# A change to a kernel

A Trainium2 kernel in raw Bass. Each change is traced through the code before it is run; then its result is given, and at the end why.

## The inputs

From the reference program:

~~~python
D_MODEL = 1024
BATCH = 1
SEQ = 512
DEPTH = 2
GRID_W = 64
CTX_LEN = 256
EPS = 1e-6
NEG_INF = -1e30
MIX_WIDTH = D_MODEL
A_GROUPS = 4
A_CHUNK = 128
A_WIDTH = MIX_WIDTH // 2
A_GDIM = A_WIDTH // A_GROUPS
B_HEADS = 8
B_WIDTH = MIX_WIDTH - A_WIDTH
B_HDIM = B_WIDTH // B_HEADS
NA_ROWS = 8
NA_COLS = 16
NA_QCB = NA_COLS
NA_KCB = 2 * NA_COLS
C_HEADS = 16
C_KV_HEADS = 4
C_HDIM = D_MODEL // C_HEADS
C_QBLOCK = 128
ROPE_THETA = 10000.0
D_FF = 2816
CONV_W = 3
N_EVEN = (DEPTH + 1) // 2
N_ODD = DEPTH // 2
IN_AB = 2 * A_WIDTH + 3 * B_WIDTH
IN_C = (C_HEADS + 2 * C_KV_HEADS) * C_HDIM
HEAD_DIM = 64
MLA_HEADS = 6
MLA_NOPE = 64
MLA_ROPE = 32
MLA_V = 64
MLA_QK = MLA_NOPE + MLA_ROPE
Q_LORA = 256
KV_LORA = 128
SWA_HEADS = 6
SWA_KV_HEADS = 2
SWA_GROUP = SWA_HEADS // SWA_KV_HEADS
WINDOW = 128
SB_HEADS = 4
BLOCK = 128
NUM_BUCKETS = 32
MAX_DISTANCE = 128
MLA_WIDTH = MLA_HEADS * MLA_V
SWA_WIDTH = SWA_HEADS * HEAD_DIM
SB_WIDTH = SB_HEADS * HEAD_DIM
def setup_inputs(seed=0):
    out = dict(first_inputs(seed))
    for name, value in second_inputs(seed + 1).items():
        if name != "x":
            out[name + "_2"] = value
    return out
def setup_inputs(seed=0):
    import zlib
    import numpy as np
    out = dict(_drawn_inputs(seed))
    spreads = {}
    factors = {'a_b_s': 2.946,
     'a_v_g': 5.291,
     'b_rpb': 5.953,
     'c_q_g': 8.0,
     'c_k_g': 8.0,
     'conv_b': 5.393,
     'q_a_norm_2': 8.0,
     'mla_q_norm_2': 8.0,
     'mla_k_norm_2': 8.0,
     'swa_q_norm_2': 7.894,
     'swa_k_norm_2': 8.0,
     'sinks_2': 200.0,
     'rel_bias_2': 2.862}
    for name, (base, spread) in spreads.items():
        noise = np.random.default_rng([zlib.crc32(name.encode()), seed]).standard_normal(out[name].shape)
        drawn = base * np.exp(spread * noise) if base else spread * noise
        out[name] = __import__('jax').numpy.asarray(drawn.astype(out[name].dtype))
    for name, factor in factors.items():
        out[name] = (out[name] * factor).astype(out[name].dtype)
    return out
~~~

## The kernel

This version passes the check below. Parts that the changes do not touch are left out, as marked.

~~~python
from contextlib import ExitStack
import itertools
import numpy as np
import concourse.bass as bass
from concourse import mybir
F32 = mybir.dt.float32
F32R = mybir.dt.float32r
I32 = mybir.dt.int32
ALU = mybir.AluOpType
ACT = mybir.ActivationFunctionType
AX_X = mybir.AxisListType.X
P = 128
D = 1024
KT = D // P
TX = 512
TC = 256
# ... lines 17 to 19 left out
GRP = NF // 2
BANK = 512
CH = 1024
RAW = 6
# ... lines 24 to 29 left out
GRID = 64
# ... lines 31 to 49 left out
        self.K, self.sem = K, K.sem
# ... lines 51 to 62 left out
    def at(self, name, n=0):
        return self.base.get(name, 0) + n
# ... lines 65 to 72 left out
    def slot(self, T, i, n=None):
        w = 1024 if T == T0 else 512
        s = i % self.ring(T)
        return self.K.pf[:, s * w:s * w + (T if n is None else n)]
# ... lines 77 to 99 left out
        K = self.K
# ... lines 101 to 109 left out
        K, c = self.K, self.c_next
        pe.wait_ge(K.sem["w_hi"], c + 1)
# ... lines 112 to 123 left out
def up_chunk(K, w, col, used, n=P):
# ... lines 125 to 127 left out
def load_chunk(K, sp, c, n=0, src=None):
    if c < K.loaded or c >= len(K.chunks):
        return
    K.loaded = c + 1
    own, a, b, _ = K.chunks[c]
# ... lines 133 to 137 left out
def split_hi(K, act, c, n=0):
    if c >= len(K.chunks) or c in K.combined:
        return
    _, a, b, _ = K.chunks[c]
    act.wait_ge(K.sem[f"raw_in{c % RAW}"], 16 * (c // RAW + 1) + n * (16 * LC // RAW))
    if c >= HL:
        act.wait_ge(K.sem["out_ready"], K.chunks[c - HL][3] + n * LT)
    act.activation(K.whi[:, c % HL, 0:a * b], K.raw[:, c % RAW, 0:a * b], ACT.Copy).then_inc(K.sem["w_hi"], 1)
def split_lo(K, pool, c, n=0):
    if c >= len(K.chunks) or c in K.combined:
        return
    _, a, b, _ = K.chunks[c]
    pool.wait_ge(K.sem["w_hi"], c + 1 + n * LC)
    pool.tensor_tensor(K.wlo[:, c % HL, 0:a * b], K.raw[:, c % RAW, 0:a * b],
                       K.whi[:, c % HL, 0:a * b].bitcast(F32), ALU.subtract).then_inc(K.sem["w_lo"], 1)
def chunk_ops(K, pe, c, n=0):
    pe.wait_ge(K.sem["w_lo"], c + 1 + n * LC)
    _, a, b, _ = K.chunks[c]
    return [w[:, c % HL, 0:a * b].rearrange("p (a b) -> p a b", a=a) for w in (K.whi, K.wlo)]
def three(pe, out, lhs, rhs, first, last):
    (lh, ll), (rh, rl) = lhs, rhs
    pe.matmul(out, lh, rh, start=first, stop=False)
    pe.matmul(out, lh, rl, start=False, stop=False)
    return pe.matmul(out, ll, rh, start=False, stop=last)
# ... lines 162 to 165 left out
        K = self.K
# ... lines 167 to 170 left out
        K = self.K
# ... lines 172 to 191 left out
        K = self.K
# ... lines 193 to 197 left out
        K = self.K
# ... lines 199 to 218 left out
        K = self.K
# ... lines 220 to 238 left out
class Ada:
    def __init__(self, K, tasks):
        self.K, self.tasks, self.t0, self.rows = K, tasks, K.ada_tasks, K.rows
        K.ada_tasks += len(tasks)
    def place(self, c):
        K = self.K
        return K.ada_raw[:, c % 2, :], K.sem[f"ada_in{c % 2}"], 16 * (c // 2 + 1)
    def load(self, sp, i, q, n=0):
        K, t = self.K, self.t0 + i
# ... lines 248 to 255 left out
        K, t = self.K, self.t0 + i
# ... lines 257 to 270 left out
        K, t = self.K, self.t0 + i
# ... lines 272 to 278 left out
    K = ph.K
# ... lines 280 to 285 left out
class Modulated(Phase):
    follower = None
# ... lines 288 to 291 left out
    def product(self, k):
        n = 2 if self.T == T0 else 3
        a = k % n * self.T
        return self.K.t2[:, :, :].rearrange("p a t -> p (a t)")[:, a:a + self.T]
# ... lines 296 to 298 left out
        K = self.K
# ... lines 300 to 304 left out
    def high(self, e):
        K = self.K
        for k in range(8):
            e.wait_ge(self.sem["xm_full"], self.at("xm_full", k + 1))
            for s, (a, w) in enumerate(parts(self.T)):
                shift = self.pre[s][1] + k
                ins = e.activation(self.put(K.xhi, k, a, w), self.like(self.product(k)[:, a:a + w]), ACT.Identity,
                                   bias=K.mod[:, shift:shift + 1])
            ins.then_inc(self.sem["xm_hi"], 1)
            if self.follower:
                e.activation(K.xf[:, k, :], self.product(k), ACT.Identity,
# ... lines 316 to 322 stand in the diff
                    e.wait_ge(self.sem["x_ready"], self.at("x_ready", i - n + 1))
                for s, (a, w) in enumerate(parts(T)):
                    ins = e.scalar_tensor_tensor(out=self.product(i)[:, a:a + w], in0=K.h[:, i, a:a + w],
# ... lines 326 to 333 stand in the diff
                    shift = self.pre[s][1] + k
                    ins = e.scalar_tensor_tensor(out=self.put(K.xlo, k, a, w), in0=self.like(self.product(k)[:, a:a + w]),
                                                 scalar=K.mod[:, shift:shift + 1],
                                                 in1=self.put(K.xhi, k, a, w).bitcast(F32), op0=ALU.add, op1=ALU.subtract)
                ins.then_inc(self.sem["x_ready"], 1)
class Norm(Modulated):
# ... lines 340 to 342 left out
        self.sums = self.norm_y + (pre is not None)
# ... lines 344 to 347 left out
        c.update(sq_ready=8 * self.sums, sq_used=7 * self.sums, r0_ready=self.sums)
# ... lines 349 to 358 left out
    def squares(self, act, n, src, ready):
        K, T = self.K, self.T
        for k in range(8):
# ... lines 362 to 364 left out
            act.activation(K.t1[:, k % 2, 0:T], src[:, k, 0:T], ACT.Square).then_inc(self.sem["sq_ready"], 1)
        act.wait_ge(self.sem["out_ready"], self.at("out_ready", n + 1))
# ... lines 367 to 369 left out
        K, T = self.K, self.T
# ... lines 371 to 376 left out
        K, T = self.K, self.T
# ... lines 378 to 390 left out
    def dve(self, e):
        K, T = self.K, self.T
# ... lines 393 to 406 left out
        if self.post is not None:
            for k in range(8):
                src = K.y[:, k, 0:T]
                self.y_read(e, k)
                if self.norm_y:
                    e.tensor_tensor(K.t2[:, k % 2, 0:T], src, K.rstd[:, 0:T], ALU.mult).then_inc(K.sem["dve_step"], 1)
# ... lines 413 to 424 left out
class FirstNorm(Norm):
# ... lines 426 to 430 left out
        c.update(first_used=8 * len(self.tasks), first_row=1, first_col=1)
        return c
    def sp(self, e):
        K, n = self.K, len(self.tasks)
# ... lines 435 to 445 left out
        K, n = self.K, len(self.tasks)
# ... lines 447 to 464 left out
    def act(self, e):
        K, n = self.K, len(self.tasks)
# ... lines 467 to 470 left out
        e.activation(K.ada_raw[0:64 * n, 0, 0:BANK], K.pf[0:64 * n, 2 * BANK:3 * BANK],
                     ACT.Copy).then_inc(self.sem["first_row"], 1)
# ... lines 473 to 476 left out
        K = self.K
# ... lines 478 to 491 left out
class Squares:
    def begin(self, kind, adds):
        self.kind, self.added, self.done, self.split_after, self.adds = kind, 0, 0, [], adds
        self.order = {7: (None, 7), 6: (6, 7, None), 5: (5, 6, None, 7)}[adds]
# ... lines 496 to 501 left out
    def squared(self, e, k):
        K, n = self.K, 2 if self.T == T0 else 3
        if k < 0:
            return
        if k == 0:
            e.preload_act_table_set("abs_reciprocal_sqrt_and_small")
            e.wait_ge(self.sem["act_lo"], self.act_lo)
# ... lines 509 to 525 left out
    def pool(self, e):
        for k in range(self.added, self.adds):
# ... lines 528 to 535 stand in the diff
        def product(x, first, last):
            for a, w in parts(self.T):
                ins = e.matmul(self.total()[:, a:a + w], self.K.mean_d[:, :], x[:, a:a + w], start=first, stop=last)
            return ins
# ... lines 540 to 549 left out
    def first_root(self, e):
        K, T = self.K, self.T
        for k in range(self.done, 8):
            self.squared(e, k)
        e.wait_ge(self.sem[self.kind + "_total"], self.at(self.kind + "_total", 1))
# ... lines 555 to 562 stand in the diff
        super().__init__(K, T, post, pre)
        self.act_lo, self.ada_read, self.tile_done, out.norm = self.at("act_lo"), K.ada_tasks, self.y_read, self
# ... lines 565 to 567 left out
        c.update(sq_ready=8, sq_used=7, **self.kind_counts())
# ... lines 569 to 577 left out
    def product(self, k):
        return super().product(k) if self.T == T0 else self.scaled(k)
# ... lines 580 to 582 left out
        K, T = self.K, self.T
# ... lines 584 to 593 left out
        K, T = self.K, self.T
# ... lines 595 to 600 left out
        K = self.K
# ... lines 602 to 614 left out
        K, T = self.K, self.T
# ... lines 616 to 633 left out
class PreNorm(Squares, Modulated):
    def __init__(self, K, pre, before_fast=False):
# ... lines 636 to 638 left out
        self.tile_done, self.ada_read, self.act_lo = K.h_done, K.ada_tasks, self.at("act_lo")
        out.norm = self
    def counts(self):
        return dict(r0_ready=1, xm_full=8, xm_hi=8, x_ready=8, xf_ready=8 * self.before_fast, **self.kind_counts())
# ... lines 643 to 646 left out
    def product(self, k):
        return self.K.pf[:, (2 + k % 3) * BANK:(3 + k % 3) * BANK]
# ... lines 649 to 652 left out
    def act(self, e):
        self.first_root(e)
        self.high(e)
# ... lines 656 to 664 stand in the diff
        e.wait_ge(K.sem["dve_step"], K.step())
        e.scalar_tensor_tensor(out=tmp, in0=tmp, scalar=-0.5, in1=r, op0=ALU.mult, op1=ALU.mult).then_inc(K.sem["dve_step"], 1)
# ... lines 667 to 672 left out
        self.gate, self.factor = gate, factor
# ... lines 674 to 680 left out
class Proj(Phase):
    def __init__(self, K, T, w, jobs, x_wait=None, tasks=(), gate=None):
        self.lead = None
        self.T, self.x_wait, self.gate, self.norm, self.pool_first, self.table = T, x_wait, gate, None, None, None
# ... lines 685 to 688 left out
        for job in jobs:
            col, n, tok, _ = job
            own = tuple(range(c, c + (n // P if n > P else 1)))
# ... lines 692 to 695 left out
        self.c0 = len(K.chunks)
        for i, ((col, n, tok, _), t, own) in enumerate(self.products):
# ... lines 698 to 717 left out
        K, T = self.K, self.T
# ... lines 719 to 732 left out
                    ins.then_inc(self.sem["out_ready"], 1)
# ... lines 734 to 741 left out
    def first_wave(self, e):
        K = self.K
        own = self.products[0][2]
# ... lines 745 to 752 left out
    def pe(self, e):
        K, T = self.K, self.T
# ... lines 755 to 771 left out
                    ins.then_inc(self.sem["out_ready"], 1)
# ... lines 773 to 777 left out
        for i, ((_, n, _, _), tok, own) in list(enumerate(self.products))[pair:]:
            if i >= early:
                self.take(e, T, i)
            if tok is None:
                wh, wl = chunk_ops(K, e, own[0])
# ... lines 783 to 798 left out
            ins.then_inc(self.sem["out_ready"], 1)
# ... lines 800 to 809 left out
        for i, ((_, n, _, read), tok, own) in enumerate(self.products):
# ... lines 811 to 815 left out
                e.wait_ge(self.sem["out_ready"], self.at("out_ready", i + 1))
# ... lines 817 to 825 left out
                e.wait_ge(self.sem["out_ready"], self.at("out_ready", i + 1))
# ... lines 827 to 841 left out
                e.wait_ge(self.sem["out_ready"], self.at("out_ready", m + 1))
# ... lines 843 to 852 left out
class Ffn(Phase):
    def __init__(self, K, T, w_up, w_down, a_col, g_col, conv, tasks, gate=None):
        self.gate, self.norm = gate, None
# ... lines 856 to 858 left out
        self.c0 = len(K.chunks)
        out0 = self.base.get("out_ready", 0)
# ... lines 861 to 868 left out
        K.y_read = K.h_done = lambda e, k: e.wait_ge(self.free(T, self.down_tile(GRP, k)), self.is_read(T, self.down_tile(GRP, k)))
    def counts(self):
        c = self.ring_counts(self.T, 12 * GRP)
        c.update(tap=4 * GRP if self.conv is not None else 0, gate=2 * GRP, prod=2 * GRP, act_hi=2 * GRP,
                 act_lo=2 * GRP)
# ... lines 874 to 891 left out
    def run(self, e, body, mod=False):
# ... lines 893 to 896 left out
        for stop in (1 + n2, 1 + n2 + n1, end):
            count = (stop - first) // 2
# ... lines 899 to 912 left out
        K = self.K
# ... lines 914 to 944 left out
    def pe(self, e):
        K, T = self.K, self.T
        def body(e, j, n):
            if j < GRP:
# ... lines 949 to 962 left out
                                ins.then_inc(self.sem["out_ready"], 1)
                for q in range(4) if j > 0 else (2, 3):
                    i = self.up_tile(j, q)
                    self.take_n(e, i, n)
                    wh, wl = chunk_ops(K, e, self.up_chunk_of(j, q), n)
# ... lines 968 to 971 left out
                    ins.then_inc(self.sem["out_ready"], 1)
            if j > 0:
                e.wait_ge(self.sem["act_lo"], self.at("act_lo", 2 * j + n * 4))
# ... lines 975 to 991 left out
                    down(m, 1, second).then_inc(self.sem["out_ready"], 1)
        self.run(e, body)
    def act(self, e):
        K, T = self.K, self.T
        def body(e, j, n):
            for i in range(2) if j < GRP else ():
# ... lines 998 to 1000 left out
                    e.wait_ge(self.sem["out_ready"], self.at("out_ready", t + 1 + n * LT))
                    if j > 0:
                        e.wait_ge(self.sem["act_lo"], self.at("act_lo", 2 * (j - 1) + i + 1 + n * 4))
# ... lines 1004 to 1009 left out
                        e.activation(dst, self.slot(T, t), ACT.Silu).then_inc(self.sem["gate"], 1)
                if self.conv is not None:
                    e.wait_ge(self.free(T, t), self.is_read(T, t) + self.free_n(n))
                    e.activation(K.t2[:, i, 0:T], K.t2[:, i, 0:T], ACT.Silu).then_inc(self.sem["gate"], 1)
                e.wait_ge(self.sem["prod"], self.at("prod", 2 * j + i + 1 + n * 4))
                if j > 1:
                    e.wait_ge(self.sem["out_ready"], self.at("out_ready", self.down_tile(j - 1, 7) + 1 + n * LT))
                e.activation(K.ahi[:, j % 2, i, 0:T], K.t1[:, i, 0:T], ACT.Copy).then_inc(self.sem["act_hi"], 1)
# ... lines 1018 to 1024 left out
    def dve(self, e):
        K, T = self.K, self.T
        def body(e, j, n):
            ada = self.ada if self.has_ada(j) else None
            for i in range(2) if j < GRP else ():
                for q in (2 * i, 2 * i + 1):
# ... lines 1031 to 1045 left out
                    elif q % 2:
                        e.wait_ge(self.sem["gate"], self.at("gate", 2 * j + i + 1 + n * 4))
                        e.tensor_tensor(K.t1[:, i, 0:T], self.slot(T, t - 1), K.t2[:, i, 0:T], ALU.mult).then_inc(self.sem["prod"], 1)
                        e.wait_ge(self.sem["prod"], self.at("prod", 2 * j + i + 1 + n * 4))
# ... lines 1050 to 1055 left out
                e.wait_ge(self.sem["out_ready"], self.at("out_ready", t + 1 + n * LT))
# ... lines 1057 to 1077 left out
    def pool(self, e):
        K, T = self.K, self.T
        def body(e, j, n):
            for i in range(2) if j < GRP else ():
                for q in (2 * i, 2 * i + 1):
                    split_lo(K, e, self.up_chunk_of(j, q) + HL, n)
                if self.conv is not None:
                    e.wait_ge(self.sem["gate"], self.at("gate", 2 * j + i + 1 + n * 4))
                    e.tensor_tensor(K.t1[:, i, 0:T], K.t1[:, i, 0:T], K.t2[:, i, 0:T], ALU.mult).then_inc(self.sem["prod"], 1)
                e.wait_ge(self.sem["act_hi"], self.at("act_hi", 2 * j + i + 1 + n * 4))
                e.tensor_tensor(K.alo[:, j % 2, i, 0:T], K.t1[:, i, 0:T],
                                         K.ahi[:, j % 2, i, 0:T].bitcast(F32), ALU.subtract).then_inc(self.sem["act_lo"], 1)
            if j > 0 and not (j == GRP and self.norm):
                for q in range(2):
# ... lines 1092 to 1122 stand in the diff
    def since(self, e, name, count, n):
        e.wait_ge(self.sem[name], self.at(name, count) + n * self.TURN[name])
    def quarters(self, x, k):
        x = x[:, :, :].rearrange("p k t -> p (k t)").rearrange("p (s k t) -> p s k t", s=6, k=4)
        return x[:, 0:4:3, k, :] if k < 4 else x[:, 1:3, k - 4, :]
    def x_set(self, i):
        K, s = self.K, self.SETS[i]
# ... lines 1130 to 1135 left out
    def pair_chunks(self, p):
        c = self.up_chunk_of(p // 2, 2 * (p % 2))
        return c, c + 1
    def raw_there(self, e, c, n):
        e.wait_ge(self.sem[f"raw_in{c % RAW}"], 16 * (c // RAW + 1) + n * (16 * LC // RAW))
    def raw_half(self, p, row, k):
        return self.four(self.K.raw[:, self.pair_chunks(p)[row] % RAW, 512 * k:512 * k + 512])
# ... lines 1143 to 1149 stand in the diff
        return self.K.h[:, 4 * (s // 2):4 * (s // 2) + 4, TX + P * (s % 2):TX + P * (s % 2) + P]
    def part(self, p, i):
        if i in self.SUMMED:
# ... lines 1153 to 1169 stand in the diff
    def run(self, e, body):
        body(e, 0, 0)
        with e.Fori(0, 4) as n:
            body(e, 1, n)
            body(e, 2, n)
# ... lines 1175 to 1190 stand in the diff
            e.tensor_tensor(s2, s1, a11, ALU.subtract).then_inc(self.sem["f_sum"], 1)
        else:
            self.since(e, "f_sum", four + 3, n)
# ... lines 1194 to 1203 stand in the diff
        if i == 6:
            ins.then_inc(self.sem["w_hi"], 2)
        else:
            ins.then_inc(self.sem["f_hi"], 1)
    def low(self, e, p, i, n):
# ... lines 1209 to 1215 stand in the diff
        elif i in (1, 2):
            ins.then_inc(self.sem["f_dlo"], 1)
        else:
# ... lines 1219 to 1246 stand in the diff
        def product(p, i, n):
# ... lines 1248 to 1260 stand in the diff
                ins = three(e, self.bank(p, i), (hi[:, k, :], lo[:, k, :]), (xh[:, k, :], xl[:, k, :]),
                            k == 0, k == 3)
            ins.then_inc(self.sem["f_prod"], 1)
        def first_pair():
# ... lines 1265 to 1270 left out
            for k in range(8):
                e.wait_ge(self.sem["x_ready"], self.at("x_ready", k - 7))
                for q, (wh, wl) in enumerate(ws):
                    ins = three(e, self.slot(TX, q), (wh[:, k, :], wl[:, k, :]),
                                (self.quarters(K.xhi, k), self.quarters(K.xlo, k)), k == 0, k == 7)
                    if k == 7:
# ... lines 1277 to 1292 stand in the diff
                second_pair()
                return
# ... lines 1295 to 1326 left out
                down(m, 1, second).then_inc(self.sem["out_ready"], 1)
        self.run(e, body)
    def act(self, e):
        K = self.K
        def turned(i, count):
            e.wait_ge(self.sem["f_turn"], self.at("f_turn", count))
            hi = self.x_set(i)[0]
            e.activation(self.four(hi), self.turned(i), ACT.Copy).then_inc(self.sem["f_thi"], 1)
# ... lines 1335 to 1349 stand in the diff
            if more:
                self.high(e, p + 1, 0, n)
            rounded(p - 1, n)
            for i in range(1, 6) if more else ():
                self.high(e, p + 1, i, n)
# ... lines 1355 to 1371 stand in the diff
                    self.copied(e, p + 1, n)
                self.high(e, p, 6, n)
# ... lines 1374 to 1385 left out
    def dve(self, e):
        K = self.K
        def turn(i, a, b, after, op=ALU.subtract):
            if after:
                e.wait_ge(self.sem["f_turn"], self.at("f_turn", after))
            e.tensor_tensor(self.turned(i), a, b, op).then_inc(self.sem["f_turn"], 1)
        def turned_low(i, count):
            hi, lo = self.x_set(i)
            e.wait_ge(self.sem["f_thi"], self.at("f_thi", count))
            e.tensor_tensor(self.four(lo), self.turned(i), self.four(hi).bitcast(F32), ALU.subtract).then_inc(self.sem["f_tlo"], 1)
# ... lines 1396 to 1404 stand in the diff
                self.since(e, "f_comb", count + 1, n)
                self.since(e, "f_prod", self.done(p, 2), n)
                out, a, b = r5, s6, self.bank(p, 2)
            elif at == 3:
                self.since(e, "f_prod", self.done(p, 3), n)
                out, a, b = K.t2[:, i, 0:TC], first, self.bank(p, 3)
            elif at == 4:
                self.since(e, "f_prod", self.done(p, 4), n)
                out, a, b = s6, s6, self.bank(p, 4)
            elif at == 5:
                self.since(e, "f_comb", count + 2, n)
                out, a, b = self.bank(p, 4), r5, self.bank(p, 4)
            elif at == 6:
                self.since(e, "f_prod", self.done(p, 5), n)
                out, a, b = K.t2[:, i, TC:TX], r5, self.bank(p, 5)
            else:
                self.since(e, "f_comb", count + 4, n)
                self.since(e, "f_prod", self.done(p, 6), n)
                out, a, b = self.bank(p, 6), s6, self.bank(p, 6)
            e.tensor_tensor(out, a, b, ALU.add).then_inc(self.sem["f_comb"], 1)
# ... lines 1425 to 1437 stand in the diff
            e.wait_ge(self.sem["xf_ready"], self.at("xf_ready"))
            turn(2, b12, b11, 0)
# ... lines 1440 to 1464 stand in the diff
            for p in (2 * j, 2 * j + 1) if j < GRP else ():
                more = p + 1 < 2 * GRP
                if more:
                    self.sums(e, p + 1, n, 0)
# ... lines 1469 to 1474 left out
                comb(p, 3, n)
                if more:
                    self.low(e, p + 1, 2, n)
                for at in (4, 5, 6):
# ... lines 1479 to 1485 stand in the diff
    def pool(self, e):
        K = self.K
        def rounded(p, n):
            j, i = divmod(p, 2)
            self.since(e, "act_hi", p + 1, n)
            e.tensor_tensor(K.flo[:, j % 2, i, :], K.t1[:, i, 0:TX], K.fhi[:, j % 2, i, :].bitcast(F32),
                            ALU.subtract).then_inc(self.sem["act_lo"], 1)
        def rest(p, n):
            more = p + 1 < 2 * GRP
            if more:
                self.low(e, p + 1, 0, n)
            rounded(p - 1, n)
            for i in (3, 4, 5) if more else ():
# ... lines 1499 to 1510 stand in the diff
                for q in range(2) if p % 2 else ():
                    split_lo(K, e, self.down_chunk_of(j, q), n)
                rest(p, n)
# ... lines 1514 to 1521 left out
        return dict(var_ready=1, std_ready=1, v_ready=1)
    def dve(self, e):
        K = self.K
# ... lines 1525 to 1541 left out
        K = self.K
        e.wait_ge(self.sem["var_ready"], self.at("var_ready", 1))
        e.activation(K.bag[:, :, 1], K.bag[:, :, 1], ACT.Sqrt, bias=K.eps[:, 0:1]).then_inc(self.sem["std_ready"], 1)
class GmlpMix(Phase):
    def __init__(self, K, gated):
        self.gated = gated
# ... lines 1548 to 1550 left out
        c.update(ya_done=4)
        return c
    def dve(self, e):
        K = self.K
        nt = T0 // P
        for i in range(5):
            if i < 4:
                e.wait_ge(self.sem["out_ready"], self.at("out_ready", i + 1))
# ... lines 1559 to 1563 left out
            if i > 0:
                g = i - 1
                e.wait_ge(self.free(T0, g), self.is_read(T0, g))
                e.tensor_tensor(K.sT[:, g, :], K.sT[:, g, :], self.gated[g], ALU.mult).then_inc(self.sem["ya_done"], 1)
    def pe(self, e):
        K = self.K
# ... lines 1570 to 1576 left out
            ins.then_inc(self.sem["out_ready"], 1)
class Split(Phase):
    def __init__(self, K, srcs, T, ready, first=0):
# ... lines 1580 to 1584 left out
        K, T = self.K, self.T
# ... lines 1586 to 1589 left out
    def low(self, e):
        K, T = self.K, self.T
        for i, src in enumerate(self.srcs):
            e.wait_ge(self.sem["mix_hi"], self.at("mix_hi", i + 1))
            e.tensor_tensor(K.xlo[:, self.first + i, 0:T], src, K.xhi[:, self.first + i, 0:T].bitcast(F32),
                                     ALU.subtract).then_inc(self.sem["mix_lo"], 1)
# ... lines 1596 to 1602 left out
class Attn(Phase):
    def __init__(self, K, groups, bias=None, keep=None):
# ... lines 1605 to 1663 left out
        K, bias = self.K, self.bias
# ... lines 1665 to 1698 left out
    def pe(self, e):
        K, n = self.K, len(self.steps)
# ... lines 1701 to 1750 left out
        for s in range(n):
            chunks = self.cb[s + 1] - self.cb[s]
# ... lines 1753 to 1763 left out
    def act(self, e):
# ... lines 1765 to 1795 left out
        for s in range(1 - self.ns, n):
            u = s + self.ns - 1
            chunks = self.cb[s + 1] - self.cb[s] if s >= 0 else 0
# ... lines 1799 to 1812 left out
        K, n = self.K, len(self.steps)
# ... lines 1814 to 1878 left out
class HeadNorm(Phase):
    def __init__(self, K, T, tiles, start=None, chunks=()):
        self.T, self.tiles, self.start = T, tiles, start
        self.rq, self.rtmp = K.rq, K.rtmp
        self.order = []
# ... lines 1884 to 1886 left out
        self.place = {x: i for i, x in enumerate(self.order)}
        super().__init__(K)
        self.c0 = len(K.chunks)
        self.chunks = chunks
        for i, (w, col, n) in enumerate(chunks):
            up_chunk(K, w, col, self.base["out_ready"] + self.place["tile", i] + 1, n)
# ... lines 1893 to 1896 left out
        c.update(sq_ready=n, r0_ready=n, qn_ready=n, qc_ready=sum(t["rope"] is not None for t in self.tiles))
# ... lines 1898 to 1901 left out
    def pe(self, e):
        K, T = self.K, self.T
        for i, (kind, j) in enumerate(self.order):
# ... lines 1905 to 1909 left out
            if kind == "tile":
# ... lines 1911 to 1914 left out
                if self.chunks:
                    wh, wl = chunk_ops(K, e, self.c0 + j)
# ... lines 1917 to 1931 left out
            ins.then_inc(self.sem["out_ready"], 1)
    def first(self, e):
        K, T = self.K, self.T
# ... lines 1935 to 1945 left out
                    ins.then_inc(self.sem["out_ready"], 1)
    def act(self, e):
        K, T = self.K, self.T
        self.settled(e)
        e.wait_ge(self.sem["out_ready"], self.at("out_ready"))
# ... lines 1951 to 1954 left out
            e.wait_ge(self.sem["out_ready"], self.at("out_ready", i + 1))
# ... lines 1956 to 2010 left out
class GroupNorm(Phase):
# ... lines 2012 to 2029 left out
    def sums(self, e):
        e.wait_ge(self.sem["bias_ready"], self.at("bias_ready"))
        for i, g in enumerate((0, 0, 1)):
            e.wait_ge(self.sem["gn_sq"], self.at("gn_sq", i + 1))
            ins = e.matmul(self.total(g), self.K.ones[:, :], self.square(i), start=(i != 1), stop=(i > 0))
            if i > 0:
                ins.then_inc(self.sem["gn_col"], 1)
# ... lines 2037 to 2102 left out
class BiasTable(Phase):
# ... lines 2104 to 2126 left out
    def distances(self, e):
        K = self.K
        rel, own = K.t2[:, 0, 0:TX], K.t2[:, 1, 0:TX]
# ... lines 2130 to 2340 left out
class WindowNorm(Phase):
# ... lines 2342 to 2352 left out
    def place(self, j):
        return self.K.pf[:, (4 + j % 2) * BANK:(5 + j % 2) * BANK]
# ... lines 2355 to 2412 left out
class MixNorm(Phase):
# ... lines 2414 to 2429 left out
    def sums(self, e, g):
        if g > 0:
            e.wait_ge(self.sem["mix_read"], self.at("mix_read", g))
        span = self.span(g)
        for i in span:
            e.wait_ge(self.sem["mix_sq"], self.at("mix_sq", i + 1))
            ins = e.matmul(self.total(), self.K.ones[:, :], self.squares[i], start=(i == span[0]), stop=(i == span[-1]))
        ins.then_inc(self.sem["mix_total"], 1)
# ... lines 2438 to 2454 left out
    def high(self, e):
        for i in range(5):
            e.wait_ge(self.sem["mix_done"], self.at("mix_done", i + 1))
            e.activation(self.K.xhi[:, self.first[i], 0:TX], self.tiles[i], ACT.Copy).then_inc(self.sem["begun_hi"], 1)
    def low(self, e):
        for i in range(5):
            k = self.first[i]
            e.wait_ge(self.sem["begun_hi"], self.at("begun_hi", i + 1))
            e.tensor_tensor(self.K.xlo[:, k, 0:TX], self.tiles[i], self.K.xhi[:, k, 0:TX].bitcast(F32),
                            ALU.subtract).then_inc(self.sem["begun_lo"], 1)
    def ready(self, e):
        e.wait_ge(self.sem["begun_lo"], self.at("begun_lo", 5))
class LastNorm(Phase):
# ... lines 2468 to 2476 left out
    def sums(self, e):
        for i in range(3):
            e.wait_ge(self.sem["sq_ready"], self.at("sq_ready", i + 1))
            e.matmul(self.total(), self.K.ones[:, :], self.square(i), start=(i == 0), stop=(i == 2)).then_inc(self.sem["sq_used"], 1)
# ... lines 2481 to 2508 left out
class MlaNorm(Phase):
# ... lines 2510 to 2523 left out
    def sums(self):
        return self.K.pf[0:96, 6 * BANK:7 * BANK]
# ... lines 2526 to 3140 left out
~~~

## The check

Each version is built for the chip and then run in the instruction-level simulator with its race detector on. The run must end, and the outputs must be finite and agree with the reference within bounds. A version can fail by a data race, a semaphore race, a deadlock, NaN or inf, wrong values, a read of memory that it has not written, or a refusal by the build. The simulator fills memory that was never written with NaN and refuses most reads of bytes that still belong to an earlier tile.

## Change 1, to the kernel above

~~~diff
--- before.py
+++ after.py
@@ -316,7 +316,8 @@
                              bias=K.mod[:, shift:shift + 1]).then_inc(self.sem["xf_ready"], 1)
     def low(self, e):
         K, T = self.K, self.T
-        for i in range(9):
+        behind = 2 if self.follower else 1
+        for i in range(8 + behind):
             if i < 8:
                 n = 2 if T == T0 else 3
                 if i >= n:
@@ -326,8 +327,8 @@
                                                  scalar=K.coef[:, 16 * s + 8 + i:16 * s + 9 + i],
                                                  in1=self.factor()[:, a:a + w], op0=ALU.mult, op1=ALU.mult)
                 ins.then_inc(self.sem["xm_full"], 1)
-            if i > 0:
-                k = i - 1
+            if i >= behind:
+                k = i - behind
                 done = "xf_ready" if self.follower else "xm_hi"
                 e.wait_ge(self.sem[done], self.at(done, k + 1))
                 for s, (a, w) in enumerate(parts(T)):
@@ -528,8 +529,6 @@
             self.add(e, k)
         for c in self.split_after:
             split_lo(self.K, e, c)
-        if self.follower:
-            self.follower.first_low(e)
     def summed(self, e):
         e.wait_ge(self.sem["ada_read"], self.ada_read)
         e.wait_ge(self.sem["bias_ready"], self.at("bias_ready"))
@@ -555,8 +554,6 @@
         e.activation(K.rstd[:, 0:T], self.total(), ACT.Abs_reciprocal_sqrt, bias=K.eps[:, 0:1]).then_inc(self.sem["r0_ready"], 1)
         for c in self.split_after:
             split_hi(K, e, c)
-        if self.follower:
-            self.follower.first_high(e)
 class InnerNorm(Squares, Norm):
     def __init__(self, K, T, post, pre, out):
         self.begin("y", 7 if isinstance(out, Proj) else 5 if T == T0 else 6)
@@ -656,9 +653,6 @@
     def dve(self, e):
         K = self.K
         self.gains(e, 0)
-        if self.follower:
-            self.follower.sums(e, 1, 0, 0)
-            self.follower.sums(e, 1, 0, 1)
         e.wait_ge(self.sem["r0_ready"], self.at("r0_ready", 1))
         r, tmp = K.rstd[:, 0:TX], self.factor()
         e.scalar_tensor_tensor(out=tmp, in0=self.total(), scalar=EPS, in1=r, op0=ALU.add, op1=ALU.mult).then_inc(K.sem["dve_step"], 1)
@@ -1092,31 +1086,27 @@
                     split_lo(K, e, self.down_chunk_of(j, q) + HL, n)
         self.run(e, body)
 class FastFfn(Ffn):
-    FIRST_ORDER = (0, 5, 3, 1, 2, 4, 6)
     SETS = (0, 4, None, 1, 5, 2, 3)
     SUMMED = {4: 1, 2: 2, 1: 3, 5: 4}
     LOW = {0: 1, 3: 2, 4: 3, 5: 4}
-    FIRST_SPLIT = {0: 1, 3: 2, 5: 3, 1: 4, 2: 5, 4: 6}
     def __init__(self, K, w_up, w_down, gate, before):
         before.follower = self
         super().__init__(K, TX, w_up, w_down, 0, DFF, None, [], gate)
         c0, out0 = self.c0, self.base.get("out_ready", 0)
-        for c in range(2):
-            K.chunks[c0 + c] = (*K.chunks[c0 + c][:3], out0 + c + 1)
-        for p in range(1, 2 * GRP):
+        for p in range(2, 2 * GRP):
             K.combined.update(self.pair_chunks(p))
         for j in range(1, GRP + 1):
             for q in range(2):
                 c = self.down_chunk_of(j, q)
-                K.chunks[c] = (*K.chunks[c][:3], out0 + 2 + 8 * j)
+                K.chunks[c] = (*K.chunks[c][:3], out0 + 4 + 8 * j)
         K.y_read = K.h_done = lambda e, k: e.wait_ge(self.sem["f_add"], self.at("f_add", 8 * GRP + k + 1))
         spare = (c0 + 1) % HL
         self.whi, self.wlo = [[five[:, 0, :], five[:, 2, :], five[:, 3, :], five[:, 1, :], w[:, spare, 0:512],
                                five[:, 4, :], w[:, spare, 512:1024]] for five, w in ((K.whi5, K.whi), (K.wlo5, K.wlo))]
     def counts(self):
         self.ring_T = TX
-        n, m = 2 * GRP - 1, 2 * GRP
-        return dict(out_ready=2 + 8 * GRP, f_turn=4, f_thi=4, f_tlo=3, f_fourth=1, f_prod=7 * n, f_hi=6 * n, f_lo=4 * n, f_dlo=2 * n, f_copy=n - 1,
+        n, m = 2 * GRP - 2, 2 * GRP
+        return dict(out_ready=4 + 8 * GRP, f_turn=4, f_thi=4, f_tlo=3, f_fourth=1, f_prod=7 * n, f_hi=6 * n, f_lo=4 * n, f_dlo=2 * n, f_copy=n,
                     f_sum=4 * n, f_snap=n, f_comb=7 * n, f_add=8 * (GRP + 1), gate=m, prod=m, act_hi=m, act_lo=m)
     TURN = dict(out_ready=16, f_prod=28, f_hi=24, f_lo=16, f_dlo=8, f_copy=4, f_sum=16, f_snap=4, f_comb=28, f_add=16, gate=4, prod=4,
                 act_hi=4, act_lo=4, w_hi=LC, w_lo=LC)
@@ -1143,7 +1133,7 @@
     def four(self, x):
         return x.rearrange("p (k c) -> p k c", k=4)
     def sum_tile(self, p, i):
-        if p > 1 and i in (1, 2):
+        if i in (1, 2):
             b = 8 - i
             return self.four(self.K.pf[:, b * BANK:(b + 1) * BANK])
         s = self.SUMMED[i] - 1
@@ -1153,17 +1143,11 @@
             return self.sum_tile(p, i)
         return self.raw_half(p, *{0: (0, 0), 3: (0, 1), 6: (1, 1)}[i])
     def done(self, p, i):
-        order = self.FIRST_ORDER if p == 1 else range(7)
-        return 7 * (p - 1) + list(order).index(i) + 1
-    def place(self, p, i):
-        return 6 * (p - 1) + (self.FIRST_SPLIT[i] if p == 1 else i + 1)
+        return 7 * (p - 2) + i + 1
     def bank(self, p, i):
         a, b, c = (3, 4, 5) if p % 2 else (2, 0, 1)
-        if p == 1 and i == 2:
-            b_ = 2
-        else:
-            b_ = {0: a, 3: a, 6: a, 1: b, 4: b, 2: c, 5: c}[i]
-        return self.K.pf[:, b_ * BANK:b_ * BANK + TC]
+        own = {0: a, 3: a, 6: a, 1: b, 4: b, 2: c, 5: c}[i]
+        return self.K.pf[:, own * BANK:own * BANK + TC]
     def down_bank(self, j, m):
         b = (3, 4, 5, 2, 0, 1)[m % 6] if j == GRP else m % 3
         return self.K.pf[:, b * BANK:(b + 1) * BANK]
@@ -1175,16 +1159,16 @@
         for j in (9, 10, 11):
             body(e, j, 0)
     def sums(self, e, p, n, part):
-        K, four = self.K, 4 * (p - 1)
+        K, four = self.K, 4 * (p - 2)
         a11, a12, a21, a22 = [self.raw_half(p, row, k) for row in range(2) for k in range(2)]
         s1, s2, s3, s4 = [self.sum_tile(p, i) for i in (2, 1, 4, 5)]
         if part == 0:
             for c in self.pair_chunks(p):
                 self.raw_there(e, c, n)
-            if p > 1:
-                self.since(e, "f_lo", 4 * (p - 1), n)
-                self.since(e, "f_copy", p - 1, n)
-                a21 = s1
+            if p > 2:
+                self.since(e, "f_lo", 4 * (p - 2), n)
+            self.since(e, "f_copy", p - 1, n)
+            a21 = s1
             e.tensor_tensor(s3, a11, a21, ALU.subtract).then_inc(self.sem["f_sum"], 1)
             e.tensor_tensor(s1, a21, a22, ALU.add).then_inc(self.sem["f_sum"], 1)
             self.since(e, "f_sum", four + 2, n)
@@ -1194,10 +1178,12 @@
             e.tensor_tensor(s4, a12, s2, ALU.subtract).then_inc(self.sem["f_sum"], 1)
     def high(self, e, p, i, n):
         K = self.K
-        if p > 1:
+        if p > 2:
             self.since(e, "f_prod", self.done(p - 1, i), n)
+        elif i in (4, 6):
+            self.since(e, "out_ready", 2, n)
         if i in self.SUMMED:
-            self.since(e, "f_sum", 4 * (p - 1) + (3 if i == 2 else 4 if i == 1 else self.SUMMED[i]), n)
+            self.since(e, "f_sum", 4 * (p - 2) + (3 if i == 2 else 4 if i == 1 else self.SUMMED[i]), n)
         else:
             self.raw_there(e, self.pair_chunks(p)[i == 6], n)
         ins = e.activation(self.four(self.whi[i]), self.part(p, i), ACT.Copy)
@@ -1209,7 +1195,7 @@
         if i == 6:
             e.wait_ge(self.sem["w_hi"], self.pair_chunks(p)[1] + 1 + n * LC)
         else:
-            self.since(e, "f_hi", self.place(p, i), n)
+            self.since(e, "f_hi", 6 * (p - 2) + i + 1, n)
         ins = e.tensor_tensor(self.four(self.wlo[i]), self.part(p, i), self.four(self.whi[i]).bitcast(F32), ALU.subtract)
         if i == 6:
             ins.then_inc(self.sem["w_lo"], 2)
@@ -1219,28 +1205,16 @@
             ins.then_inc(self.sem["f_lo"], 1)
     def copied(self, e, p, n):
         self.raw_there(e, self.pair_chunks(p)[1], n)
-        self.since(e, "f_dlo", 2 * (p - 1), n)
+        if p > 2:
+            self.since(e, "f_dlo", 2 * (p - 2), n)
         e.activation(self.sum_tile(p, 2), self.raw_half(p, 1, 0), ACT.Copy).then_inc(self.sem["f_copy"], 1)
-    def first_high(self, e):
-        K, c = self.K, self.pair_chunks(1)[0]
-        self.raw_there(e, c, 0)
-        e.activation(K.whi5[:, 0:2, :], K.raw[:, c % RAW, :].rearrange("p (a b) -> p a b", a=2), ACT.Copy).then_inc(self.sem["f_hi"], 2)
-        for i in (5, 1, 2):
-            self.high(e, 1, i, 0)
-    def first_low(self, e):
-        K, c = self.K, self.pair_chunks(1)[0]
-        self.since(e, "f_hi", 2, 0)
-        e.tensor_tensor(K.wlo5[:, 0:2, :], K.raw[:, c % RAW, :].rearrange("p (a b) -> p a b", a=2),
-                        K.whi5[:, 0:2, :].bitcast(F32), ALU.subtract).then_inc(self.sem["f_lo"], 2)
-        for i in (5, 1, 2):
-            self.low(e, 1, i, 0)
     def down_high(self, e, j, q, n):
         K, c = self.K, self.down_chunk_of(j, q)
         self.raw_there(e, c, n)
         if j == GRP and q == 0:
-            self.since(e, "f_prod", 7 * (2 * GRP - 1), 0)
+            self.since(e, "f_prod", 7 * (2 * GRP - 2), 0)
         else:
-            self.since(e, "out_ready", 2 + 8 * (j - 1), n)
+            self.since(e, "out_ready", 4 + 8 * (j - 1), n)
         e.activation(K.whi[:, c % HL, :], K.raw[:, c % RAW, :], ACT.Copy).then_inc(self.sem["w_hi"], 1)
     def pe(self, e):
         K = self.K
@@ -1248,13 +1222,17 @@
             if i == 6:
                 e.wait_ge(self.sem["w_lo"], self.pair_chunks(p)[1] + 1 + n * LC)
             elif i in (1, 2):
-                self.since(e, "f_dlo", 2 * (p - 1) + i, n)
+                self.since(e, "f_dlo", 2 * (p - 2) + i, n)
             else:
-                self.since(e, "f_lo", 4 * (p - 1) + ({0: 1, 3: 2, 5: 3, 4: 4} if p == 1 else self.LOW)[i], n)
+                self.since(e, "f_lo", 4 * (p - 2) + self.LOW[i], n)
             if i == 3:
-                self.since(e, "f_snap", p, n)
-            elif i in (4, 6) or i == 5 and p > 1:
-                self.since(e, "f_comb", 7 * (p - 1) + {4: 1, 5: 2, 6: 3}[i], n)
+                self.since(e, "f_snap", p - 1, n)
+            elif i in (4, 5, 6):
+                self.since(e, "f_comb", 7 * (p - 2) + {4: 1, 5: 2, 6: 3}[i], n)
+            if p == 2 and i in (1, 2, 4):
+                e.wait_ge(self.sem["f_tlo"], self.at("f_tlo", {1: 1, 2: 2, 4: 3}[i]))
+            elif p == 2 and i == 6:
+                e.wait_ge(self.sem["f_fourth"], self.at("f_fourth", 1))
             hi, lo = self.four(self.whi[i]), self.four(self.wlo[i])
             xh, xl = [self.four(x) for x in self.x_set(i)]
             for k in range(4):
@@ -1277,16 +1255,12 @@
                         ins.then_inc(self.sem["out_ready"], 1)
         def second_pair():
             e.wait_ge(self.sem["xf_ready"], self.at("xf_ready"))
-            for i in self.FIRST_ORDER:
-                if i == 1:
-                    e.wait_ge(self.sem["f_tlo"], self.at("f_tlo", 1))
-                elif i == 2:
-                    e.wait_ge(self.sem["f_tlo"], self.at("f_tlo", 2))
-                elif i == 4:
-                    e.wait_ge(self.sem["f_tlo"], self.at("f_tlo", 3))
-                elif i == 6:
-                    e.wait_ge(self.sem["f_fourth"], self.at("f_fourth", 1))
-                product(1, i, 0)
+            for q in (2, 3):
+                wh, wl = chunk_ops(K, e, self.c0 + q)
+                for k in range(8):
+                    ins = three(e, self.slot(TX, q + 1), (wh[:, k, :], wl[:, k, :]),
+                                (self.quarters(K.xhi, k), self.quarters(K.xlo, k)), k == 0, k == 7)
+                ins.then_inc(self.sem["out_ready"], 1)
         def body(e, j, n):
             if j == 0:
                 first_pair()
@@ -1335,15 +1309,18 @@
         def snap(p, n):
             self.since(e, "f_prod", self.done(p, 0), n)
             e.activation(K.rstd[:, TC * (p % 2):TC * (p % 2) + TC], self.bank(p, 0), ACT.Copy).then_inc(self.sem["f_snap"], 1)
+        def silu_first(p):
+            e.wait_ge(self.sem["out_ready"], self.at("out_ready", 2 * p + 1))
+            e.activation(K.t2[:, p, 0:TX], self.slot(TX, 3 * p), ACT.Silu).then_inc(self.sem["gate"], 1)
         def silu(p, n):
             gate = K.t2[:, p % 2, 0:TX]
-            self.since(e, "f_comb", 7 * (p - 1) + 6, n)
+            self.since(e, "f_comb", 7 * (p - 2) + 6, n)
             e.activation(gate, gate, ACT.Silu).then_inc(self.sem["gate"], 1)
         def rounded(p, n):
             j, i = divmod(p, 2)
             self.since(e, "prod", p + 1, n)
             if j > 0:
-                self.since(e, "out_ready", 2 + 8 * (j - 1), n)
+                self.since(e, "out_ready", 4 + 8 * (j - 1), n)
             e.activation(K.fhi[:, j % 2, i, :], K.t1[:, i, 0:TX], ACT.Copy).then_inc(self.sem["act_hi"], 1)
         def rest(p, n):
             more = p + 1 < 2 * GRP
@@ -1355,17 +1332,21 @@
             silu(p, n)
         def body(e, j, n):
             if j == 0:
+                self.copied(e, 2, 0)
+                self.high(e, 2, 0, 0)
+                split_hi(K, e, self.c0 + 3)
                 turned(2, 1)
-                e.wait_ge(self.sem["out_ready"], self.at("out_ready", 2))
-                self.high(e, 1, 4, 0)
-                snap(1, 0)
                 turned(1, 3)
-                self.high(e, 1, 6, 0)
+                silu_first(0)
+                self.high(e, 2, 1, 0)
+                self.high(e, 2, 2, 0)
                 turned(4, 2)
+                for i in (3, 4, 5):
+                    self.high(e, 2, i, 0)
+                silu_first(1)
+                rounded(0, 0)
+                e.wait_ge(self.sem["out_ready"], self.at("out_ready", 4))
                 turned(6, 4)
-                self.copied(e, 2, 0)
-                e.activation(K.t2[:, 0, 0:TX], self.slot(TX, 0), ACT.Silu).then_inc(self.sem["gate"], 1)
-                rest(1, 0)
                 return
             for p in (2 * j, 2 * j + 1) if j < GRP else ():
                 if p + 1 < 2 * GRP:
@@ -1396,9 +1377,9 @@
         def comb(p, at, n):
             i = p % 2
             first, s6, r5 = K.rstd[:, TC * i:TC * i + TC], K.t1[:, i, TX:T0], K.t2[:, i, TX:T0]
-            count = 7 * (p - 1)
+            count = 7 * (p - 2)
             if at == 1:
-                self.since(e, "f_snap", p, n)
+                self.since(e, "f_snap", p - 1, n)
                 self.since(e, "f_prod", self.done(p, 1), n)
                 out, a, b = s6, first, self.bank(p, 1)
             elif at == 2:
@@ -1425,13 +1406,16 @@
         def gated(p, n):
             i = p % 2
             self.since(e, "gate", p + 1, n)
-            if p > 1:
-                self.since(e, "act_lo", p - 1, n)
-            self.since(e, "f_comb", 7 * (p - 1) + 5, n)
+            self.since(e, "act_lo", p - 1, n)
+            self.since(e, "f_comb", 7 * (p - 2) + 5, n)
             e.tensor_tensor(K.t1[:, i, TC:TX], self.bank(p, 4), K.t2[:, i, TC:TX], ALU.mult)
             comb(p, 7, n)
-            self.since(e, "f_comb", 7 * p, n)
+            self.since(e, "f_comb", 7 * (p - 1), n)
             e.tensor_tensor(K.t1[:, i, 0:TC], self.bank(p, 6), K.t2[:, i, 0:TC], ALU.mult).then_inc(self.sem["prod"], 1)
+        def gated_first(p):
+            self.since(e, "gate", p + 1, 0)
+            e.wait_ge(self.sem["out_ready"], self.at("out_ready", 2 * p + 2))
+            e.tensor_tensor(K.t1[:, p, 0:TX], self.slot(TX, 3 * p + 1), K.t2[:, p, 0:TX], ALU.mult).then_inc(self.sem["prod"], 1)
         def first():
             xf, lo, hi = K.xf, slice(0, TC), slice(TC, TX)
             b11, b12, b21, b22 = [xf[:, 4 * k:4 * k + 4, t] for k in range(2) for t in (lo, hi)]
@@ -1440,25 +1424,17 @@
             turn(4, b22, b12, 0)
             turn(1, b22, b11, 1)
             turn(6, b21, b22, 3)
+            self.sums(e, 2, 0, 0)
+            self.sums(e, 2, 0, 1)
             turned_low(1, 2)
+            gated_first(0)
+            self.low(e, 2, 1, 0)
+            self.low(e, 2, 2, 0)
             turned_low(2, 1)
             turned_low(4, 3)
-            comb(1, 1, 0)
-            self.since(e, "gate", 1, 0)
-            e.wait_ge(self.sem["out_ready"], self.at("out_ready", 2))
-            e.tensor_tensor(K.t1[:, 0, 0:TX], self.slot(TX, 1), K.t2[:, 0, 0:TX], ALU.mult).then_inc(self.sem["prod"], 1)
-            comb(1, 2, 0)
-            comb(1, 3, 0)
-            comb(1, 4, 0)
             self.since(e, "prod", 1, 0)
             e.sem_inc(self.sem["f_add"], 8)
-            comb(1, 5, 0)
-            for part in range(2):
-                self.sums(e, 2, 0, part)
-            for i in (1, 2):
-                self.low(e, 2, i, 0)
-            comb(1, 6, 0)
-            gated(1, 0)
+            gated_first(1)
         def body(e, j, n):
             if j == 0:
                 return first()
@@ -1479,7 +1455,7 @@
                     comb(p, at, n)
                 gated(p, n)
             for m in range(8):
-                self.since(e, "out_ready", 2 + 8 * (j - 1) + m + 1, n)
+                self.since(e, "out_ready", 4 + 8 * (j - 1) + m + 1, n)
                 self.gate.add(K, e, m, self.down_bank(j, m)).then_inc(self.sem["f_add"], 1)
         self.gate.begin(K, e)
         self.run(e, body)
@@ -1499,12 +1475,14 @@
                 self.low(e, p + 1, i, n)
         def body(e, j, n):
             if j == 0:
-                self.low(e, 1, 4, 0)
-                self.low(e, 1, 6, 0)
+                self.low(e, 2, 0, 0)
+                split_lo(K, e, self.c0 + 3)
+                for i in (3, 4, 5):
+                    self.low(e, 2, i, 0)
+                rounded(0, 0)
                 hi, lo = self.x_set(6)
                 e.wait_ge(self.sem["f_thi"], self.at("f_thi", 4))
                 e.tensor_tensor(self.four(lo), self.turned(6), self.four(hi).bitcast(F32), ALU.subtract).then_inc(self.sem["f_fourth"], 1)
-                rest(1, 0)
                 return
             for p in (2 * j, 2 * j + 1) if j < GRP else ():
                 self.low(e, p, 6, n)
~~~

### Trace

**Step 1. The diff in order.**
- `Modulated.low`: low part lags by `behind`, 2 with a follower (product ring, `x_ready`).
- `Squares.pool`, `first_root`, `PreNorm.dve`: `first_low`, `first_high` and two `sums(e, 1, ...)` go.
- `FastFfn.__init__`/`counts`: pair 1 leaves `K.combined`; the override of chunks c0, c0+1 goes; offset 2 becomes 4; n = 2*GRP-2.
- `sum_tile`, `done`, `bank`: base pair 2; banks 6, 7 for i in (2, 1).
- `sums`, `high`, `low`, `copied`: counts from p-2, waits guarded by `p > 2`.
- `pe`: pair 1 becomes direct products in slots 3, 4; pair 2 waits on `f_tlo`, `f_fourth`.
- `act`, `dve`, `pool` for j == 0: `silu_first`, `gated_first`, splitting of chunk c0+3, pair 2 prepared.

**Step 2. Does the lag starve the product ring?** With n = 3, trip i waits for `x_ready` i-2. Before trip i the lows 0..i-3 have run, which is i-2 increments. Trip 3 needs 1 and has low(0) from trip 2; trip 7 needs 5 and has 5; trips 8 and 9 finish lows 6 and 7. A ring of 2 would starve, but the follower's norm is `PreNorm`, whose products are `(2 + k % 3) * BANK` at width TX. It closes there.

**Step 3. Totals.** D_FF/128 = 22 tiles gives GRP = 11, pairs 2..21, n = 20. `f_copy`: pair 2 in j = 0, pairs 3..21 in the body: 20. `f_prod` 140; the `down_high` of j == GRP with q == 0 waits for `7 * (2 * GRP - 2)` = 140, which is `done(21, 6)` = 133+7. `out_ready`: 2+2+88 = 92 = `4 + 8 * GRP`. `gate`, `prod`, `act_hi`: 22 with the two first ones; rounded(1) comes from rest(2).

**Step 4. Which weight slots does pair 1 use?** HL's line is left out. Down chunks are c0+8+6(j-1)+q, and the last are c0+64, c0+65. Only the q == 0 one waits for all products, as it would if it lands on `spare = (c0 + 1) % HL`; HL = 3 fits. Then c0+2 has slot 2 and c0+3 reuses c0's slot 0, relative to c0. The spare, used by operands 4 and 6, stays apart. `split_hi(K, e, self.c0 + 3)` waits for `K.chunks[c0][3]`. Without the override that is the value of the left-out `Ffn.__init__`, expected to be out0+1. Chunk c0+2's split stands in left-out look-ahead code, which skipped it only because it was in `K.combined`.

Operands 4 and 6 of pair 2 wait for `out_ready` 2, the last use of chunk c0+1. The first `down_high` waits for 4, the last use of c0+2 and c0+3.

**Step 5. Does `turned(6)` overwrite live input?** `quarters` reads sets 0, 3, 1, 2, so both direct pairs need set 3, and `SETS[6]` is 3. ScalarE waits for `out_ready` 4 before `turned(6, 4)`; the pool low waits for `f_thi` 4. Sets 4 and 5, written by `turned(1)` and `turned(4)`, are outside `quarters`. `turn(2, b12, b11, 0)` then `turn(1, b22, b11, 1)` shows the differences formed in place in `K.xf`, so the early writes of t1 and t2 do not meet them.

**Step 6. Semaphore numbers.** ScalarE issues high 0, 1, 2, 3, 4, 5, so `f_hi` is i+1, as `low` expects. Pool issues 0, 3, 4, 5: `LOW` 1, 2, 3, 4. `f_thi` rises for 2, 1, 4, 6, matching `turned_low(1, 2)`, `(2, 1)`, `(4, 3)` and pool's 4. `f_tlo` then counts 1, 2, 4, matching the product's waits.

**Step 7. PSUM.** Pair 0 is in banks 0 and 1, pair 1 in 3 and 4. `product(2, 1)` writes bank 0 and waits for `f_dlo` 1, from a VectorE low after `gated_first(0)`, which waited for `gate` 1. So both readers are done; bank 1 follows through `f_dlo` 2. `product(3, 0)` writes bank 3 after `f_lo` 5, through a ScalarE high later than `silu_first(1)`; bank 4 waits for `f_dlo` 3, after `gated_first(1)`. The Trainium skill states strict FIFO for the ScalarE and VectorE queues.

Banks 6 and 7: `copied(2)` writes bank 6 before `sums` waits for `f_copy` 1. Each sum has at most one PSUM input. High 1 waits for `f_sum` 4, high 2 for 3; low(1) in bank 7 may overlap high(2) in bank 6, which are different banks, where the skill's PSUM page reports no collision. Norm readers finished before `xm_full` 8, which ScalarE waited for. Pool's lows 0, 3, 4, 5 read only raw or `K.h`.

Banks 3 and 4 held norm products; the first pair waits for the whole `x_ready` and the second for `xf_ready`.

**Step 8. Does any queue cycle?** ScalarE: `copied`, high 0, split c0+3 (`out_ready` 1), turned, `silu_first(0)`, high 1 (VectorE sums need only `f_copy` and turns). VectorE's `gated_first(0)` needs gate 1 and `out_ready` 2; its lows need `f_hi` 3; then `f_thi` 3. PE's fourth product needs `split_lo(c0+3)`, which pool reaches after low 0. `rounded(0)` needs `prod` 1, already issued. `silu_first(1)` needs `out_ready` 3. No wait points back.

**Step 9. The loop, where p = 2 returns with n > 0.** `self.high(e, p, 6, n)` for p = 2 now takes the `elif`: `out_ready` 2+16n, not `f_prod` 28n. For n = 1 that is 18, the sixth down product of j = 2 (12 + 6). Is the earlier product(5, 6) finished by then? It is if PE issues both pairs before the downs. That order is in left-out lines, but downs use banks 0..2, the even pair's, which fits downs after the odd pair. The skill's TensorE page has matmuls complete in program order, so 18 then covers the spare slot. Those downs depend on ScalarE and VectorE work of body j = 2, before this wait, so no cycle. The last trip n = 3 waits for 50, j = 6's sixth down, alike. The other guarded calls in the loop use p+1 >= 3. Static waits on `f_tlo` stay met.

**Step 10. Remaining reuse.** `gated(2)` waits for `act_lo` 1, pool's rounded(0), before rewriting t1; comb(2, 3) rewrites t2 after VectorE's own wait for `prod` 1, the increment of `gated_first(0)`. `f_add` gains 8 after `prod` 1, as the gate totals expect.

**Step 11. Weighing.** No printed line yields a fault. The riskiest new access is the spare slot's rewrite by `high(p = 2, 6)` in later turns, closed by `self.since(e, "out_ready", 2, n)` with PE order. The left-out used-count of chunk c0 leaves a smaller doubt. A pass is expected; a race would be the likeliest miss.

Verdict before the run: it passes the check (chance of passing: 83 in 100).

### Result

The version passed the check. It also gave the right result on a Trainium2 chip.

## Why change 1 passed

A near version failed with a data race:

~~~text
RaceCondition: Single-core race (core 0)
WRITE(s_whi) without proper synchronization with prior op READ(s_whi) which is PE instruction #12043, but this WRITE is only synchronized with PE instructions through #12041.
Prior Instruction I-11238 :  PE Matmult out=[dt.float32@psum_set+1536:[[4096, 128], [1, 256]]] in=[dt.float32r@s_xlo_set+3072:[[6144, 128], [1, 256]], dt.float32r@s_whi_set+512:[[3072, 128], [1, 128]]] start_tensor_calc=False stop_tensor_calc=False tile_size=(128, 128) tile_position=(0, 0) 
[cut]
~~~

From that version to this one:

~~~diff
--- before.py
+++ after.py
@@ -1182,5 +1182,5 @@
             self.since(e, "f_prod", self.done(p - 1, i), n)
         elif i in (4, 6):
-            e.wait_ge(self.sem["out_ready"], self.at("out_ready", 2))
+            self.since(e, "out_ready", 2, n)
         if i in self.SUMMED:
             self.since(e, "f_sum", 4 * (p - 2) + (3 if i == 2 else 4 if i == 1 else self.SUMMED[i]), n)
~~~

The easiest break is the reuse of operand 6's slot, `w[:, spare, 512:1024]`, around the loop. Pair 1's direct products count in `out_ready` and no longer in `f_prod`, so `high` waits on `f_prod` only under `if p > 2`. The loop body written for p = 2 runs again for pairs 6, 10 and 14. There `self.high(e, p, 6, n)` must still wait for the preceding odd pair's product 6.

`self.since(e, "out_ready", 2, n)` does that: with `TURN` 16 it asks for 18, 34 and 50. At n = 1, 18 = 4 + 8 + 6 is body 2's sixth down product, which the pass shows to be late enough for product(5, 6).

The near version waited for a fixed 2, already met. Its message fits. The read has `s_whi_set+512` in rows of 3072 (three slots), `s_xlo_set+3072` (set 3, as `SETS[6]` says) and output 1536 (bank 3, an odd pair's). It is likely product(5, 6) at k = 0. ScalarE was ordered only through #12041, likely the end of product(5, 5), because `silu` waits for comb 6, which waits for `done(p, 5)`. The unordered read is #12043.

The rule, that a write needs an ordering with the earlier read, comes from the message; the counts come from the code. The near version on a chip: not run.

The trace in hindsight. Step 9 decided it, and step 11 named the right line.

False words:
- Step 4, "Down chunks are c0+8+6(j-1)+q": at j = 11 this gives c0+68, against its own c0+64.
- Step 7, "read only raw or K.h": `low` also reads `self.whi[i]`.
- Step 7, "the first pair waits for the whole x_ready": the wait is `k - 7`, the full count only at k = 7.
- Step 8, "sums need only `f_copy` and turns": `raw_there` is waited for too.

None changes the outcome. Step 4's layout, step 5's in-place `turned` and step 9's PE order rested on left-out lines. The result settles the doubts over c0's used-count and PE order for this check. HL = 3 follows from the message's 3072 stride.

When a special case for the first pair guards a slot that is rewritten each turn, in code that a loop reruns with a turn number, check that its wait advances with the turn, and that the count reached each turn lies after the last read of the slot being rewritten.
